# A change to a kernel

A Trainium2 kernel in raw Bass. Each change is traced through the code before it is run; then its result is given, and at the end why.

## The inputs

From the reference program:

~~~python
D_MODEL = 2048
BATCH = 1
SEQ = 512
DEPTH = 1
DEC_BATCH = 8
DEC_SEQ = 4
PAST_LEN = 2048
PAGE_SIZE = 128
A_HEADS = 16
A_HEAD_DIM = 64
A_WIDTH = A_HEADS * A_HEAD_DIM
DECAY_RANK = 64
ICLR_RANK = 64
A_COLS = 4 * A_WIDTH + DECAY_RANK + ICLR_RANK
GN_EPS = 64e-5
B_HEADS = 16
B_KV_HEADS = 4
B_GROUP = B_HEADS // B_KV_HEADS
B_HEAD_DIM = 64
B_WIDTH = B_HEADS * B_HEAD_DIM
B_KV_WIDTH = B_KV_HEADS * B_HEAD_DIM
B_COLS = 2 * B_WIDTH + 6 * B_KV_WIDTH + 3 * B_HEADS
CMP_BLOCK = 32
CMP_STRIDE = 16
SEL_BLOCK = 64
N_SELECT = 16
N_LOCAL = 2
WINDOW = 512
Q_BLOCK = 128
SEL_Q_BLOCK = 16
FORCED_SCORE = 1e4
ATTN_SCALE = B_HEAD_DIM ** -0.5
IN_COLS = A_COLS + B_COLS + 2 * D_MODEL
RMS_EPS = 1e-6
NEG = -1e30
kernel_name = 'hybrid_rwkv7_nsa_step'
~~~

The reference program's inputs, by name, type and shape:

~~~text
x_prompt: float32 [1, 512, 2048]
x_sample: float32 [8, 4, 2048]
cache_cmp_kv: float32 [1, 160, 128, 2, 4, 64]
cache_sel_kv: float32 [1, 160, 128, 2, 4, 64]
cache_win_kv: float32 [1, 8, 512, 2, 4, 64]
state_rwkv: float32 [1, 8, 16, 64, 64]
state_shift: float32 [1, 8, 4224]
page_table: int32 [8, 16]
norm_in: float32 [1, 2048]
w_in: float32 [1, 2048, 11952]
mu_shift: float32 [1, 4224]
w0: float32 [1, 1024]
w_up: float32 [1, 64, 1024]
a0: float32 [1, 1024]
a_up: float32 [1, 64, 1024]
k_k: float32 [1, 1024]
k_a: float32 [1, 1024]
r_k: float32 [1, 16, 64]
gn_w: float32 [1, 1024]
gn_b: float32 [1, 1024]
cmp_pos_k: float32 [1, 32, 64]
cmp_pos_v: float32 [1, 32, 64]
w_cmp_k: float32 [1, 64, 64]
w_cmp_v: float32 [1, 64, 64]
w_pa: float32 [1, 1024, 2048]
w_pb: float32 [1, 1024, 2048]
w_o: float32 [1, 2048, 2048]
norm_out: float32 [2048]
~~~

## The kernel

This version passes the check below. Parts that the changes do not touch are left out, as marked.

~~~python
from contextlib import ExitStack
import numpy as np
import concourse.bass as bass
from concourse import mybir
F32 = mybir.dt.float32
F32R = mybir.dt.float32r
I32 = mybir.dt.int32
ALU = mybir.AluOpType
ACT = mybir.ActivationFunctionType
AX = mybir.AxisListType
P = 128
D_MODEL = 2048
KD = D_MODEL // P
SEQ, DEC_B, DEC_T = 512, 8, 4
NS = DEC_B * DEC_T
NT = SEQ + NS
# ... lines 17 to 23 left out
COL_Q, COL_GB, COL_C, COL_S, COL_W = 4224, 5248, 6272, 6784, 7296
COL_GATE = 7808
N_GATE = 48
ROW_M = COL_GATE + P
N_ROWS = ROW_M + 2 * D_MODEL
# ... lines 29 to 66 left out
class Shared:
    def __init__(self, nc, A, ctx):
# ... lines 69 to 74 left out
        self.ident = sb("ident", [P, P])
# ... lines 76 to 87 left out
        sem = nc.alloc_semaphore
        self.nc, self.A, self.T, self.acc = nc, A, T, acc
# ... lines 90 to 129 left out
    def evacuate(self, act, s, dst, scale=1.0):
# ... lines 131 to 133 left out
CH = 64
# ... lines 135 to 137 left out
STRIDE = 16
(MU, W0, A0, KK_K, KA, RK, GNW, GNB) = (0, 4, 5, 6, 7, 8, 9, 10)
N_PAR = 12
LAST_TOKENS = slice(SEQ - 1, NT, 4)
# ... lines 142 to 197 left out
def rwkv(nc, A, T, block):
    place, done_at, out_at, held, bank_of = job_tables()
    with ExitStack() as ctx:
        sb = lambda name, shape: ctx.enter_context(nc.sbuf_tensor(name, shape, F32))
        sem = nc.alloc_semaphore
        bank = ctx.enter_context(nc.psum_tensor("rbank", [P, 4, 512], F32))
        W, acc = T.W.stage(0, FRONT_CHUNKS), T.W.acc
        ident, xh, xl = T.ident, T.xh, T.xl
        epsg, eps = sb("epsg", [P, 1]), sb("eps", [P, 1])
        with ExitStack() as early:
            own = lambda name, shape: early.enter_context(nc.sbuf_tensor(name, shape, F32))
            xT = own("xT", [P, KD, NT])
            sq, rs = [own(f"sq{j}", [P, NT]) for j in range(2)], own("rs", [P, NT])
            g_in, ones = own("g_in", [P, KD]), own("ones", [P, P])
# ... lines 212 to 215 left out
        G = sb("G", [P, 2, NCH, P])
# ... lines 217 to 244 left out
        consts, wup_in = sem("r_consts"), [sem(f"r_wup{j}") for j in range(2)]
# ... lines 246 to 264 left out
        def _(sp):
            for q in range(4):
                sp.dma_start(xT[:, 4 * q:4 * q + 4, :], A["xT"][:, 4 * q:4 * q + 4, :]).then_inc(x_in, 16)
                if q == 0:
                    sp.dma_start(g_in[:, :], A["g_in"]).then_inc(g_ld, 16)
# ... lines 270 to 272 left out
            sp.dma_start(ident[:, :], A["ident"]).then_inc(consts, 16)
            sp.wait_ge(xl_ready, KD)
            for dst, src in ((headsum, "headsum"), (headmean, "headmean"), (mask, "rmask"), (lora_mu, "lora_mu"),
                             (lora_shift, "lora_shift"), (par, "par"), (shift, "shift")):
                sp.dma_start(dst[:], A[src]).then_inc(consts, 16)
# ... lines 278 to 293 left out
        def _(pool):
            nc.gpsimd.memset(ones[:, :], 1.0).then_inc(ones_set, 1)
            stores = [0]
            def background(upto):
                while stores[0] < len(plain) and (plain[stores[0]] + 1) * PIECES <= upto:
# ... lines 299 to 301 left out
                    pool.dma_start(A["uT"][c * P:c * P + P, :], T.ub[n % 2][:, :]).then_inc(stored[n % 2], 16)
                    stores[0] += 1
            def send_tail(i, p):
                taken(pool, (i, "tail"))
                of = lambda name, rows: A[name][rows, 0:4 * A_WIDTH].rearrange("a (f p c) -> a f p c", f=4, p=8)[:, :, p, :]
                pool.dma_start(of("p_shift", slice(0, 1)), tail[0:1, :, :]).then_inc(tail_sent, 16)
                pool.dma_start(of("s_shift", slice(0, DEC_B)), tail[1:N_LAST, :, :]).then_inc(tail_sent, 16)
# ... lines 309 to 348 left out
        def _(dve):
# ... lines 350 to 358 left out
            for k in range(KD + 1):
                if k < KD:
                    stt(out=xT[:, k, :], in0=xT[:, k, :], scalar=g_in[:, k:k + 1], in1=rs[:, :],
# ... lines 362 to 382 left out
            dve.wait_ge(consts, 16 * N_CONST)
# ... lines 384 to 442 left out
            def normal_pieces(i):
                def inverse(q):
                    if q == 0:
                        dve.wait_ge(std_ready, i)
                    cols = slice(q * P, (q + 1) * P)
# ... lines 448 to 457 left out
            for i in range(8):
# ... lines 459 to 484 left out
                def g_quarter(q):
                    dve.wait_ge(pe_jobs, done_at[i, f"G{q}"])
                    src = bank[:, bank_of[i, f"G{q}"], :].rearrange("p (n c) -> p n c", c=P)
                    tt(G[:, q % 2, 4 * (q // 2):4 * (q // 2) + 4, :], src,
# ... lines 489 to 525 left out
                for n in range(NCH):
# ... lines 527 to 542 left out
                    for h, hp in enumerate((slice(0, CH), slice(CH, P))):
                        dst, src = there[hp, h * CH:(h + 1) * CH], bank[hp, bank_of[i, f"S{n}"], 0:CH]
                        if n:
                            last = stt(out=dst, in0=src, scalar=last_p[hp], in1=Sd[hp, h * CH:(h + 1) * CH],
                                       op0=ALU.mult, op1=ALU.add)
                        else:
                            last = ts(dst, src, last_p[hp], None, ALU.mult)
# ... lines 550 to 560 left out
        def _(act):
# ... lines 562 to 608 left out
            def out(i, name, dst, src=None, func=ACT.Copy, **kw):
                background(place[i, name])
                act.wait_ge(pe_jobs, done_at[i, name])
                f(dst, bank[:, bank_of[i, name], :] if src is None else src, func, **kw).then_inc(ev_act, 1)
# ... lines 613 to 620 left out
            def head_zw(i, p):
# ... lines 622 to 624 left out
                out(i, "zw", two(sw), bank[:, b:b + 2, 0:HALF], ACT.Sigmoid, bias=par[:, p, W0:W0 + 1])
            def head_za(i, p):
                b = bank_of[i, "za"]
                out(i, "za", two(a), bank[:, b:b + 2, 0:HALF], ACT.Sigmoid, bias=par[:, p, A0:A0 + 1])
# ... lines 629 to 676 left out
            for i in range(8):
# ... lines 678 to 705 left out
                f(gate[:, :], u4[:, G_, 0:SEQ], ACT.Sigmoid).then_inc(gate_ready, 1)
# ... lines 707 to 737 left out
        def _(pe):
# ... lines 739 to 757 left out
            def last_rows(i, name, fields):
                job(i, name)
                for n, src in enumerate(fields):
                    ins = nc.tensor.transpose(bank[0:N_LAST, bank_of[i, name], n * P:(n + 1) * P], src, ident[:, :])
                done(ins)
            def head(name, i, p):
                job(i, name)
                if name in ("zw", "za"):
                    if name == "zw":
                        pe.wait_ge(wup_in[p % 2], 16 * (p // 2 + 1))
                    rows = slice(0, HD) if name == "zw" else slice(HD, P)
                    for h in range(2):
                        ins = mm(bank[:, bank_of[i, name] + h, 0:HALF], wup[p % 2][rows, :],
                                 lora[rows, h * HALF:(h + 1) * HALF], start=True, stop=True)
# ... lines 772 to 774 left out
                else:
# ... lines 776 to 780 left out
                    for f, t in enumerate(parts):
                        ins = nc.tensor.transpose(bank[0:NS, bank_of[i, name], f * P:(f + 1) * P], t, ident[:, :])
                done(ins)
            H = (slice(0, CH), slice(CH, P))
# ... lines 785 to 792 left out
            def state_out(i):
                job(i, "S_out", (i - 1, f"S{NCH - 1}"))
                done(nc.tensor.transpose(bank[:, bank_of[i, "S_out"], 0:P], S[NCH % 2][:, :], ident[:, :]))
            background(40)
            pe.wait_ge(consts, 16 * N_CONST)
# ... lines 798 to 803 left out
            for i in range(8):
                background(place[i, "N"])
                pe.wait_ge(operands, i + 1)
                def bk_turned(name, n0):
                    job(i, name)
                    for n in range(4):
                        ins = nc.tensor.transpose(bank[:, bank_of[i, name], n * P:(n + 1) * P],
                                                  BK[:, n0 + n, :, :].rearrange("p a c -> p (a c)"), ident[:, :])
                    done(ins)
                def v_turned(name, n0):
                    job(i, name)
                    for n in range(4):
                        c = V_ * NT + (n0 + n - 1) * CH
                        ins = nc.tensor.transpose(bank[:, bank_of[i, name], n * P:(n + 1) * P],
                                                  u_flat[:, c:c + P], ident[:, :])
# ... lines 819 to 859 left out
                both("kk_tok", KK, lambda hp, n: ident[hp, hp])
# ... lines 861 to 926 left out
def rest(nc, A, T, block):
# ... lines 928 to 930 left out
    CMP = [s for s in KV if ORDER[s] < 53]
    with ExitStack() as ctx:
        sb = lambda name, shape: ctx.enter_context(nc.sbuf_tensor(name, shape, F32))
        ps = lambda name, shape: ctx.enter_context(nc.psum_tensor(name, shape, F32))
        sem = nc.alloc_semaphore
# ... lines 936 to 951 left out
        table_in, rows_in, consts = sem("b_table"), [sem(f"b_rows{j}") for j in range(2)], sem("b_consts")
# ... lines 953 to 970 left out
        def _(sp):
# ... lines 972 to 978 left out
            for h in range(W.h0, W.h1):
# ... lines 980 to 989 left out
                if h == W.h0:
                    for dst, src in ((pos_s, "pos_s"), (pos_w, "pos_c"), (wbd, "wbd"), (w_kv, "w_kv")):
                        sp.dma_start(dst[:], A[src]).then_inc(consts, 16)
            T.end(sp, None, 0)
        @block.gpsimd
        def _(pool):
            enter(pool)
            for s in KV:
                f = s - FIRST
                pool.wait_ge(full_ev, f + 1)
                src = u_tok[f % 2]
                pool.dma_start(A["u_tok"][:, :, (f + 1) * P:(f + 2) * P], src[:, :, :]).then_inc(tok_out[f % 2], 16)
                if f < 12:
                    dst = A[("p_cmp", "p_sel", "p_win")[f // 4]].rearrange("(t p) c -> p t c", p=P)
                    pool.dma_start(dst[:, :, f % 4 * P:(f % 4 + 1) * P], src[:, :, :]).then_inc(tok_out[f % 2], 16)
# ... lines 1005 to 1015 left out
        def _(act):
            f = nc.scalar.activation
            def evacuate(s):
# ... lines 1019 to 1031 left out
                if s not in CMP:
                    act.dma_start(A["uT"][c * P:c * P + P, :], dst).then_inc(stored[n % 4], 16)
# ... lines 1034 to 1076 left out
        def _(dve):
# ... lines 1078 to 1083 left out
            def weighted(s, pos, src, dst):
                for half in range(2):
                    w = pos[:, half, s:s + 1]
                    if s == 0:
                        chained(v.tensor_scalar(dst(half), src, w, None, ALU.mult))
                    else:
                        dve.wait_ge(chain, count[0] - 1)
                        chained(stt(out=dst(half), in0=src, scalar=w, in1=dst(half), op0=ALU.mult, op1=ALU.add))
            def shifted(out, by_page):
                dve.wait_ge(chain, count[0])
                c0, c1 = (by_page(C[half]) for half in range(2))
# ... lines 1095 to 1102 left out
            def sample_step(b, s):
                if s == 0:
                    if b == 0:
                        enter(dve)
                        dve.wait_ge(consts, 64)
                    dve.wait_ge(rows_in[b % 2], 16 * N_PAGES * (b // 2 + 1))
                weighted(s, pos_s, X[b % 2][:, :, s, :], lambda half: C[half][:, :].rearrange("p (q x) -> p q x", q=N_PAGES))
# ... lines 1110 to 1117 left out
            def prompt_step(k, s):
# ... lines 1119 to 1121 left out
                src = cpX[:, 2 * k:2 * k + 2, 0:SEQ].rearrange("p g (n s) -> p g n s", s=STRIDE)[:, :, :, s]
                weighted(s, pos_w[:, k], src, lambda half: C[half][:, 0:2 * N].rearrange("p (g n) -> p g n", g=2))
# ... lines 1124 to 1138 left out
        def _(pe):
            mm = nc.tensor.matmul
            def transposes(s):
# ... lines 1142 to 1149 left out
                src = cpX[:, CMP.index(s), :] if s in CMP else ub[store_at[s] % 4][:, :]
                nc.tensor.transpose(tps[0:NS, 0:P], src[:, SEQ:NT], T.ident[:, :])
                for t in range(4):
                    ins = nc.tensor.transpose(tpf[f % 2][:, t, :], src[:, t * P:(t + 1) * P], T.ident[:, :])
                ins.then_inc(full_tp, 1)
            def product(b):
# ... lines 1156 to 1158 left out
                else:
                    pe.wait_ge(consts, 64)
# ... lines 1161 to 1167 left out
                else:
                    pe.wait_ge(pooled_ready, b + 1)
                    x, k, v = pooled[b % 2], slice(0, HD), slice(HD, P)
                    for g2, rows in enumerate((k, v)):
                        mm(ps_c[rows, 0:2, :], w_kv[k, :], x[k, g2:G_KV:2, :], start=True, stop=True)
# ... lines 1173 to 1186 left out
def rwkv_samples(nc, A, ctx):
    sb = lambda name, shape: ctx.enter_context(nc.sbuf_tensor(name, shape, F32))
    sem = nc.alloc_semaphore
# ... lines 1190 to 1217 left out
    def act_before(act):
# ... lines 1219 to 1221 left out
        f(gate[:, :, :], g, ACT.Sigmoid).then_inc(act_done, 1)
# ... lines 1223 to 1326 left out
def attend_prompt(nc, A, T, block):
    place, done_at, out_at, bank_of, held = prompt_jobs()
    with ExitStack() as ctx:
        sb = lambda name, shape: ctx.enter_context(nc.sbuf_tensor(name, shape, F32))
        sem = nc.alloc_semaphore
# ... lines 1332 to 1340 left out
        S, PT = ([sb(f"a_{n}{j}", [P, 2, SEQ]) for j in range(2)] for n in ("S", "PT"))
# ... lines 1342 to 1364 left out
        def load_row(eng, w):
# ... lines 1366 to 1368 left out
            for k in range(2):
                eng.dma_start(q[j][k * HD:(k + 1) * HD, :], A["uT"][row:row + HD, 0:SEQ]).then_inc(row_in[j], 16)
# ... lines 1371 to 1373 left out
        def _(sp):
            def load_keys(g):
                j = g % 2
                dma = lambda dst, src: sp.dma_start(dst, src).then_inc(keys_in[j], 16)
                dma(kcT[j][:, :], A["kcT"][DEC_B, g // 2, (g % 2) * HD:(g % 2 + 1) * HD, 0:N_CMP_PAD])
                for k, col in enumerate((COL_S, COL_W)):
                    dma(kT[j][k * HD:(k + 1) * HD, :], A["uT"][col + g * HD:col + (g + 1) * HD, 0:SEQ])
            def load_values(g):
                j = g % 2
                dma = lambda dst, src: sp.dma_start(dst, src).then_inc(values_in[j], 16)
# ... lines 1384 to 1430 left out
        def _(act):
            f = nc.scalar.activation
            highs, evacs = [W.h0 + 2], [W.s0]
            def evacuate(s):
# ... lines 1435 to 1440 left out
                act.dma_start(A["uT"][c * P:c * P + P, :], T.ub[n % 2][:, :]).then_inc(stored[n % 2], 16)
# ... lines 1442 to 1482 left out
            f(gates[:, :, :], gates[:, :, :], ACT.Sigmoid).then_inc(gates_ready, 1)
# ... lines 1484 to 1584 left out
        def _(pe):
# ... lines 1586 to 1607 left out
            def row_turned(w):
                b = job("CT", w)
                pe.wait_ge(c_exp, N_TILE * (w + 1))
                done(nc.tensor.transpose(b[:, 0:P], Sc[w % 2][:, :, :].rearrange("p t n -> p (t n)"), T.ident[:, :]))
            def score(u):
                w, t = divmod(u, N_TILE)
                banks = [job(f"S{k}", u) for k in range(2)]
                for k, rows in enumerate((slice(0, HD), slice(HD, P))):
                    done(mm(banks[k][:, 0:keys(t)], q[w % 2][rows, t * P:(t + 1) * P], kT[w // REP % 2][rows, 0:keys(t)],
                            start=True, stop=True))
            def turn(u):
                t = u % N_TILE
                for k in range(2):
                    b = job(f"T{k}", u)
                    pe.wait_ge(exp_done, 2 * u + k + 1)
                    for n in range(t + 1):
                        ins = nc.tensor.transpose(b[:, n * P:(n + 1) * P], S[u % 2][:, k, n * P:(n + 1) * P], T.ident[:, :])
# ... lines 1625 to 1691 left out
def attend_samples(nc, A, T, block):
    order, place, done_at, out_at, bank_of, held = sample_jobs()
    W = T.W.stage(PROMPT_CHUNKS, N_CHUNK)
    with ExitStack() as ctx:
        sb = lambda name, shape: ctx.enter_context(nc.sbuf_tensor(name, shape, F32))
        sem = nc.alloc_semaphore
# ... lines 1698 to 1718 left out
        table_in, bias_in, consts, q_in = sem("d_table_in"), sem("d_bias_in"), sem("d_consts"), sem("d_q_in")
# ... lines 1720 to 1776 left out
        def _(pool):
# ... lines 1778 to 1785 left out
            for dst, src in ((overlap, "overlap"), (gsum, "gsum"), (selc, "selc"), (lower, "lower"), (gmask, "gmask")):
                pool.dma_start(dst[:], A[src]).then_inc(consts, 16)
# ... lines 1788 to 1800 left out
        def _(act):
            f = nc.scalar.activation
            loads, highs, evacs = [W.h0 + 4], [W.h0 + 2], [W.s0]
            def evacuate(s):
# ... lines 1805 to 1810 left out
                act.dma_start(A["uT"][c * P:c * P + P, :], T.ub[n % 2][:, :]).then_inc(stored[n % 2], 16)
# ... lines 1812 to 1827 left out
            def out(job, dst, src):
                background(place[job])
                act.wait_ge(pe_jobs, done_at[job])
                f(dst, src, ACT.Copy).then_inc(ev_act, 1)
# ... lines 1832 to 1849 left out
            for g2 in range(2):
                for gp in range(2):
                    row = COL_Q + (2 * gp + g2) * REP * HD
                    act.dma_start(q_raw[g2 * HD:(g2 + 1) * HD, gp, :, :],
                                  A["uT"][row:row + REP * HD, SEQ:NT].rearrange("(r d) n -> d r n", r=REP)).then_inc(q_in, 16)
            for k, col in enumerate((COL_W, COL_S)):
                act.dma_start(kN[:, k, :, :], A["uT"][col:col + 2 * P, SEQ:NT].rearrange("(g p) n -> p g n", g=2)).then_inc(q_in, 16)
# ... lines 1857 to 1862 left out
            for g2 in range(2):
                rows = slice(g2 * HD, (g2 + 1) * HD)
                for gp in range(2):
                    ins = f(q[rows, :, gp, g2 * 16:(g2 + 1) * 16].rearrange("p b (t r) -> p b t r", r=REP),
                            q_raw[rows, gp, :, :].rearrange("p r (b t) -> p b t r", t=DEC_T), ACT.Copy)
            ins.then_inc(q_ready, 1)
            f(tok_gates[:, :], tok_gates[:, :], ACT.Sigmoid).then_inc(gates_ready, 1)
# ... lines 1870 to 1906 left out
        def _(dve):
# ... lines 1908 to 1954 left out
            dve.wait_ge(consts, 16 * N_CONSTS)
# ... lines 1956 to 2001 left out
        def _(pe):
# ... lines 2003 to 2008 left out
            rows = lambda b2, gp: slice(b2 * HD + gp * 32, b2 * HD + gp * 32 + 32)
            PAIRS = [(b2, gp) for b2 in range(2) for gp in range(2)]
            keys_of = lambda u, b2: kU[u % N_RING][:, b2, :, :]
            def small(b, bp):
                pe.wait_ge(kc_in, 32 * (bp + 1))
                for b2, gp in PAIRS:
                    at = 2 * bp + b2
                    mm(b[rows(b2, gp), 0:P], q[:, at, gp, :], kC[:, b2, gp, :], start=True, stop=True)
                    for k in range(2):
                        c = P + k * DEC_T
                        ins = mm(b[rows(b2, gp), c:c + DEC_T], q[:, at, gp, :], kN[:, k, gp, at * DEC_T:(at + 1) * DEC_T],
                                 start=True, stop=True)
                return ins
            def scores(b, bp, u):
                pe.wait_ge(k_in[u % N_RING], arrivals(u))
                for b2, gp in PAIRS:
                    if u % N_UNIT == 0:
                        rhs = keys_of(u, b2).rearrange("p c n -> p (c n)")[:, gp * WINDOW:(gp + 1) * WINDOW]
                        out = b[rows(b2, gp), :]
                    else:
                        rhs = keys_of(u, b2)[:, :, gp * P:(gp + 1) * P]
                        out = b[rows(b2, gp), :].rearrange("p (a k) -> p a k", k=PAGE)
                    ins = mm(out, q[:, 2 * bp + b2, gp, :], rhs, start=True, stop=True)
                return ins
            def turn(b, bp, n):
# ... lines 2034 to 2037 left out
                for k in range(4):
                    a = 512 * n + k * P
                    ins = nc.tensor.transpose(b[:, k * P:(k + 1) * P], S[:, a:a + P], T.ident[:, :])
                return ins
            def values(b, bp, n):
# ... lines 2043 to 2046 left out
                for c in range(4):
                    for b2, gp in PAIRS:
                        ins = mm(b[rows(b2, gp), c0:c0 + P], PT[u % 3][:, c, rows(b2, gp)],
# ... lines 2050 to 2052 left out
                    pe.wait_ge(vcn_in, 64 * (bp + 1))
                    ins = new_values(b, 0)
                return ins
            def new_values(b, k):
                for b2, gp in PAIRS:
                    c0 = P * (1 - k)
                    ins = mm(b[rows(b2, gp), c0:c0 + P], PTn[:, k, rows(b2, gp)], vN[:, b2, 1 - k, gp * P:(gp + 1) * P],
                             start=False, stop=True)
                return ins
            def last_values(b, bp):
                taken(pe, ("ptc", bp))
                new_values(b, 1)
                for b2, gp in PAIRS:
                    ins = mm(b[rows(b2, gp), 2 * P:3 * P], PTc[bp % 2][:, rows(b2, gp)], vC[:, b2, gp, :], start=True, stop=True)
                return ins
            background(SAMPLE_START)
            enter(pe)
            pe.wait_ge(gates_ready, 1)
            for bp in range(N_BP):
                ins = mm(bank[:, BANK_A, bp * N_GATE:(bp + 1) * N_GATE], spread[:, bp, :], tok_gates[:, :], start=True, stop=True)
            ins.then_inc(gates_spread, 1)
            pe.wait_ge(consts, 16 * N_CONSTS)
            pe.wait_ge(q_ready, 1)
            pe.wait_ge(gates_set, 1)
            for job in order:
                name, bp = job
                background(place[job])
                if held[job] is not None:
                    taken(pe, held[job])
                b = bank[:, bank_of[job], :]
                if name == "sm":
                    ins = small(b, bp)
                elif name == "ptc":
                    pe.wait_ge(c_norm, bp + 1)
                    ins = nc.tensor.transpose(b[:, 256:256 + P], Sc[:, :], T.ident[:, :])
                elif name == "imp":
                    taken(pe, ("ptc", bp))
                    ins = mm(b[:, 384:384 + N_SEL], PTc[bp % 2][:, :], overlap[:, :], start=True, stop=True)
                elif name == "imp2":
                    taken(pe, ("imp", bp))
                    ins = mm(b[:, 448:448 + N_SEL], gsum[:, :], imp[:, :], start=True, stop=True)
                elif name in ("W", "K0", "K1", "K2", "K3"):
                    ins = scores(b, bp, KEYS.index(job))
                elif name in ("TW", "T0", "T1", "T2", "T3"):
                    ins = turn(b, bp, ("TW", "T0", "T1", "T2", "T3").index(name))
                elif name == "Tn":
                    pe.wait_ge(n_exp, bp + 1)
                    for k in range(2):
                        ins = nc.tensor.transpose(b[0:DEC_T, k * P:(k + 1) * P], Sn[bp % 2][:, k, :], T.ident[:, :])
                elif name == "Pn":
                    ins = last_values(b, bp)
                else:
                    ins = values(b, bp, ("PW", "P0", "P1", "P2", "P3").index(name))
                ins.then_inc(pe_jobs, 1)
            background(SAMPLE_PIECES)
        T.n_ended, T.pe_end = 4, (W.half_done, W.h1)
KW = A_WIDTH // P
N_OUT = D_MODEL // P
def merge_and_out(nc, A):
    with ExitStack() as ctx:
        sb = lambda name, shape, dt=F32: ctx.enter_context(nc.sbuf_tensor(name, shape, dt))
        sem = nc.alloc_semaphore
        o_lo = sb("m_o_lo", [P, KD, NT], F32R)
        w = [sb(f"m_w{j}", [P, KD, P]) for j in range(2)]
        w_hi, w_lo = ([sb(f"m_w_{n}{j}", [P, KD, P], F32R) for j in range(2)] for n in ("hi", "lo"))
        gates = [sb(f"m_gates{j}", [P, 2, NT]) for j in range(2)]
        prod = sb("m_prod", [P, 2, NT])
        xr, sq = (sb("m_" + n, [P, 2, NT]) for n in ("xr", "sq"))
        oa_s, ob_s = (t[0:NS, :, :].rearrange("p a n -> p (a n)")[:, 0:1024] for t in (xr, sq))
        ident, ones, g_out, eps = sb("m_ident", [P, P]), sb("m_ones", [P, P]), sb("m_g_out", [P, KD]), sb("m_eps", [P, 1])
        own = lambda stack, name, shape, dt: stack.enter_context(nc.sbuf_tensor(name, shape, dt))
        with ExitStack() as place:
            o_hi = own(place, "m_o_hi", [P, KD, NT], F32R)
            with ExitStack() as upper:
                buf = own(upper, "m_buf", [P, KD * NT], F32)
                o_raw = own(upper, "m_o_raw", [P, KD, NT], F32)
                gT = buf[:, 0:KW * NT].rearrange("p (k n) -> p k n", n=NT)
                ob_tok = buf[:, KW * NT:KW * NT + 4096].rearrange("p (t n) -> p t n", t=4)
                sg = o_raw[:, KW:KD, :]
            m_hi, m_lo = (own(place, "m_m_" + n, [P, KD, NT], F32R) for n in ("hi", "lo"))
        h = own(ctx, "m_h", [P, KD, NT], F32)
        ps = [[ctx.enter_context(nc.psum_tensor(f"m_ps{j}{k}", [P, 2, 512], F32)) for k in range(2)] for j in range(2)]
        sum_sq = ps[0][1]
        g_in, ob_in, oa_in, consts = sem("m_g_in"), sem("m_ob_in"), sem("m_oa_in"), sem("m_consts")
        sig, silu, tps, taken, o_hi_done, o_lo_done = (
            sem("m_" + n) for n in ("sig", "silu", "tps", "taken", "o_hi_done", "o_lo_done"))
        w_in, gates_in, x_in = ([sem(f"m_{n}{j}") for j in range(2)] for n in ("w_in", "gates_in", "x_in"))
        w_hi_done, w_lo_done, mm_done, multiplied, m_sum, m_hi_done, m_lo_done = (
            sem("m_" + n) for n in ("w_hi_done", "w_lo_done", "mm_done", "multiplied", "m_sum", "m_hi_done", "m_lo_done"))
        added, squared, summed, rooted, scaled, sent = (
            sem("m_" + n) for n in ("added", "squared", "summed", "rooted", "scaled", "sent"))
        chain, settled, ones_set, gated = sem("m_chain"), sem("m_settled"), sem("m_ones_set"), sem("m_gated")
        block = ctx.enter_context(nc.Block(no_gpsimd_drain=True))
        two = lambda t: t.rearrange("p (a n) -> p a n", a=2)
        @block.sync
        def _(sp):
            def weights(c, j):
                src = A["w_mo"][bass.ds(c, 1)].rearrange("a p k n -> (a p) k n")
                sp.dma_start(w[j][:, :, :], src).then_inc(w_in[j], 16)
            def merge_gates(c, j):
                src = A["uT"][ROW_M:N_ROWS, :].rearrange("(k c p) n -> c p k n", k=2, p=P)[bass.ds(c, 1)]
                sp.dma_start(gates[j][:, :, :], src.rearrange("a p k n -> (a p) k n")).then_inc(gates_in[j], 16)
            def residual(n, j):
                sp.dma_start(xr[:, j, :], A["xT"][:, bass.ds(n, 1), :].rearrange("p a n -> p (a n)"))\
                    .then_inc(x_in[j], 16)
            sp.dma_start(ob_tok, A["obN"]).then_inc(ob_in, 16)
            sp.dma_start(o_raw[:, 0:KW, 0:SEQ], A["oaT"].rearrange("c p n -> p c n")).then_inc(oa_in, 16)
            for c in range(2):
                weights(c, c)
                merge_gates(c, c)
            with sp.Fori(1, 8) as i:
                for j in range(2):
                    c = i * 2 + j
                    sp.wait_ge(w_lo_done, c - 1)
                    weights(c, j)
                    sp.wait_ge(multiplied, c + 1)
                    merge_gates(c, j)
            for c in (N_OUT, N_OUT + 1):
                sp.wait_ge(w_lo_done, c - 1)
                weights(c, c % 2)
            for n in range(2):
                residual(n, n)
            with sp.Fori(9, 16) as i:
                for j in range(2):
                    c = i * 2 + j
                    sp.wait_ge(w_lo_done, c - 1)
                    weights(c, j)
                    sp.wait_ge(added, c - 1 - N_OUT)
                    residual(c - N_OUT, j)
        @block.gpsimd
        def _(pool):
            nc.gpsimd.memset(ones[:, :], 1.0).then_inc(ones_set, 1)
            for q in range(4):
                pool.wait_ge(scaled, 4 * q + 4)
                pool.dma_start(A["yT"][:, 4 * q:4 * q + 4, :], h[:, 4 * q:4 * q + 4, :]).then_inc(sent, 16)
            pool.wait_ge(sent, 64)
# ... lines 2189 to 2205 stand in the diff
                f(w_hi[j][:, :, :], w[j][:, :, :], ACT.Copy).then_inc(w_hi_done, 1)
            act.wait_ge(w_in[0], 16)
            f(w_hi[0][:, :, :], w[0][:, :, :], ACT.Copy).then_inc(w_hi_done, 1)
            for c in range(KW):
                act.wait_ge(taken, c + 1)
                f(o_hi[:, c, :], o_raw[:, c, :], ACT.Copy)
                f(o_hi[:, KW + c, :], o_raw[:, KW + c, :], ACT.Copy).then_inc(o_hi_done, 1)
            with act.Fori(0, 8) as i:
                for j in range(2):
                    c = i * 2 + j
                    act.wait_ge(gates_in[j], i * 16 + 16)
                    f(gates[j][:, :, :], gates[j][:, :, :], ACT.Sigmoid).then_inc(gated, 1)
                    high_part(c + 1, 1 - j)
                    act.wait_ge(m_sum, c + 1)
                    f(m_hi[:, bass.ds(c, 1), :].rearrange("p a n -> p (a n)"), prod[:, 0, :], ACT.Copy)\
                        .then_inc(m_hi_done, 1)
            def square(c, j):
                n = c - N_OUT
                act.wait_ge(added, n + 1)
                act.wait_ge(summed, n + 1)
                src = h[:, n, :] if isinstance(c, int) else h[:, bass.ds(n, 1), :].rearrange("p a n -> p (a n)")
                f(sq[:, j, :], src, ACT.Square).then_inc(squared, 1)
            with act.Fori(8, 15) as i:
                for j in range(2):
                    c = i * 2 + j
                    high_part(c + 1, 1 - j)
                    square(c, j)
            high_part(31, 1)
            square(30, 0)
            square(31, 1)
            act.wait_ge(summed, 2 + N_OUT)
            f(two(prod[:, 0, :]), sum_sq[:, :, 0:HALF], ACT.Sqrt, bias=eps[:, 0:1], scale=1.0 / D_MODEL).then_inc(rooted, 1)
        @block.vector
        def _(dve):
            v = nc.vector
            link = same_engine(dve, chain)
            link(v.memset(eps[:, :], RMS_EPS))
            dve.sem_inc(multiplied, 2)
            def low_part(c, j):
# ... lines 2245 to 2254 stand in the diff
                for k in (c, KW + c):
                    ins = v.tensor_tensor(o_lo[:, k, :], o_raw[:, k, :], o_hi[:, k, :].bitcast(F32), ALU.subtract)
                ins.then_inc(o_lo_done, 1)
            for c in range(KW):
                dve.wait_ge(tps, c + 1)
                p = ps[c % 2]
                v.tensor_tensor(o_raw[:, KW + c, 0:SEQ], p[0][:, 0, :], gT[:, c, 0:SEQ], ALU.mult)
                v.tensor_tensor(o_raw[:, KW + c, SEQ:NT], p[1][:, 0, 0:NS], gT[:, c, SEQ:NT], ALU.mult)
                v.tensor_copy(o_raw[:, c, SEQ:NT], p[1][:, 0, NS:2 * NS]).then_inc(taken, 1)
                if c:
                    o_low(c - 1)
            o_low(KW - 1)
            dve.wait_ge(o_lo_done, KW)
            link.restart()
            with dve.Fori(0, 8) as i:
                for j in range(2):
                    c = i * 2 + j
                    low_part(c + 1, 1 - j)
                    dve.wait_ge(mm_done, c + 2)
                    dve.wait_ge(gated, c + 1)
                    for k in range(2):
                        ins = v.tensor_tensor(two(prod[:, k, :]), ps[j][k][:, :, 0:HALF], two(gates[j][:, k, :]), ALU.mult)
                    ins.then_inc(multiplied, 1)
                    dve.wait_ge(multiplied, c + 3)
                    v.tensor_tensor(prod[:, 0, :], prod[:, 0, :], prod[:, 1, :], ALU.add).then_inc(m_sum, 1)
                    dve.wait_ge(m_hi_done, c + 1)
                    one = lambda t: t[:, bass.ds(c, 1), :].rearrange("p a n -> p (a n)")
                    v.tensor_tensor(one(m_lo), prod[:, 0, :], one(m_hi).bitcast(F32), ALU.subtract).then_inc(m_lo_done, 1)
                    dve.wait_ge(m_lo_done, c + 1)
            def add_residual(c, j):
                n = c - N_OUT
                dve.wait_ge(mm_done, c + 2)
                dve.wait_ge(x_in[j], (n - j) * 8 + 16)
                dst = h[:, n, :] if isinstance(c, int) else h[:, bass.ds(n, 1), :].rearrange("p a n -> p (a n)")
                v.tensor_tensor(two(dst), ps[j][0][:, :, 0:HALF], two(xr[:, j, :]), ALU.add).then_inc(added, 1)
            with dve.Fori(8, 15) as i:
                for j in range(2):
                    c = i * 2 + j
                    low_part(c + 1, 1 - j)
                    add_residual(c, j)
            low_part(31, 1)
            add_residual(30, 0)
            add_residual(31, 1)
            dve.wait_ge(rooted, 1)
            link(v.reciprocal(prod[:, 1, :], prod[:, 0, :]))
            dve.wait_ge(consts, 32)
            dve.wait_ge(squared, N_OUT)
            for k in range(N_OUT):
                v.scalar_tensor_tensor(out=h[:, k, :], in0=h[:, k, :], scalar=g_out[:, k:k + 1], in1=prod[:, 1, :],
                                       op0=ALU.mult, op1=ALU.mult).then_inc(scaled, 1)
        @block.tensor
        def _(pe):
            mm = nc.tensor.matmul
            pe.sem_inc(mm_done, 1)
            pe.sem_inc(summed, 2)
            pe.wait_ge(consts, 32)
            pe.wait_ge(ob_in, 16 * 10)
            for c in range(KW):
                if c >= 2:
                    pe.wait_ge(taken, c - 1)
                p = ps[c % 2]
                cols = slice(c * P, (c + 1) * P)
                for t in range(4):
                    nc.tensor.transpose(p[0][:, 0, t * P:(t + 1) * P], ob_tok[:, t, cols], ident[:, :])
                mm(p[1][:, 0, 0:NS], ob_s[:, cols], ident[0:NS, 0:NS], start=True, stop=True)
                mm(p[1][:, 0, NS:2 * NS], oa_s[:, cols], ident[0:NS, 0:NS], start=True, stop=True).then_inc(tps, 1)
            pe.wait_ge(o_lo_done, KW)
            def product(out, j, tiles, x_hi, x_lo):
                parts = ((w_hi[j], x_hi), (w_hi[j], x_lo), (w_lo[j], x_hi))
                for k in tiles:
                    for n, (a, x) in enumerate(parts):
                        for half in range(2):
                            ins = mm(out[:, half, 0:HALF], a[:, k, :], x[:, k, half * HALF:(half + 1) * HALF],
                                     start=(k == tiles[0] and n == 0), stop=(k == tiles[-1] and n == 2))
                return ins
            with pe.Fori(0, 8) as i:
                for j in range(2):
                    c = i * 2 + j
                    pe.wait_ge(w_lo_done, c + 1)
                    pe.wait_ge(multiplied, c + 1)
                    pe.sem_inc(settled, 1)
                    product(ps[j][0], j, range(KW), o_hi, o_lo)
                    product(ps[j][1], j, range(KW, KD), o_hi, o_lo).then_inc(mm_done, 1)
            pe.wait_ge(m_lo_done, N_OUT)
            pe.wait_ge(ones_set, 1)
            def square_sum(n, j):
                pe.wait_ge(squared, n + 1)
                pe.sem_inc(settled, 1)
                for half in range(2):
                    ins = mm(sum_sq[:, half, 0:HALF], ones[:, :], sq[:, j, half * HALF:(half + 1) * HALF],
                             start=(isinstance(n, int) and n == 0), stop=(isinstance(n, int) and n == N_OUT - 1))
                ins.then_inc(summed, 1)
            def y_chunk(c, j):
                pe.wait_ge(w_lo_done, c + 1)
                if isinstance(c, int) and c < N_OUT + 2:
                    pe.wait_ge(multiplied, 2 + N_OUT)
                else:
                    pe.wait_ge(added, c - 1 - N_OUT)
                pe.sem_inc(settled, 1)
                product(ps[j][0], j, range(KD), m_hi, m_lo).then_inc(mm_done, 1)
            y_chunk(16, 0)
            y_chunk(17, 1)
            square_sum(0, 0)
            with pe.Fori(9, 16) as i:
                for j in range(2):
                    c = i * 2 + j
                    y_chunk(c, j)
                    square_sum(c - N_OUT - 1, 1 - j)
            square_sum(N_OUT - 1, 1)
def program(nc, A):
    with ExitStack() as front:
        before = nc.snapshot_sems()
        T = Shared(nc, A, front)
        with nc.Block(no_gpsimd_drain=True) as block:
            for stage in (rwkv, rest, attend_prompt, attend_samples):
                stage(nc, A, T, block)
        nc.clear_and_free_semaphores(nc.allocated_since(before))
        nc.all_engine_barrier()
    merge_and_out(nc, A)
def laid_out(i):
    w = i["w_in"][0].reshape(KD, P, -1).transpose(1, 0, 2)
    w = np.concatenate([w[:, :, :COL_GATE + N_GATE], np.zeros((P, KD, P - N_GATE), np.float32),
                        w[:, :, COL_GATE + N_GATE:]], axis=2)
    w_all = w.reshape(P, 2, KH, N_CHUNK, P).transpose(3, 1, 0, 2, 4)[ORDER].reshape(2 * N_CHUNK, P, KH, P)
    x = np.concatenate([i["x_prompt"].reshape(SEQ, D_MODEL), i["x_sample"].reshape(NS, D_MODEL)])
    per_channel = lambda v: v.reshape(-1, P).T
    out = {
        "x": x,
        "xT": x.T.reshape(KD, P, NT).transpose(1, 0, 2),
        "g_in": per_channel(i["norm_in"][0]),
        "w_all": w_all,
        "par": np.concatenate([i["mu_shift"][0][:4 * A_WIDTH].reshape(4, 8, P).transpose(1, 2, 0)]
                              + [i[n][0].reshape(8, P, 1) for n in ("w0", "a0", "k_k", "k_a", "r_k", "gn_w", "gn_b")]
                              + [np.zeros((8, P, 1), np.float32)], axis=2).transpose(1, 0, 2),
        "wup": np.concatenate([i["w_up"][0], i["a_up"][0]]).reshape(P, 8, P).transpose(1, 0, 2),
        "lora_mu": i["mu_shift"][0][4 * A_WIDTH:].reshape(P, 1),
        "shift": i["state_shift"][0][:, :4 * A_WIDTH].reshape(DEC_B, 4, 8, P).transpose(3, 2, 1, 0),
        "lora_shift": i["state_shift"][0][:, 4 * A_WIDTH:].T,
        "stab": np.stack([np.repeat(i[n][0].reshape(16, HD), DEC_B, axis=0)
# ... lines 2394 to 2413 left out
        "g_out": per_channel(i["norm_out"][0] if i["norm_out"].ndim > 1 else i["norm_out"]),
# ... lines 2415 to 2417 left out
def constants():
# ... lines 2419 to 2457 left out
    return {
        "ident": np.eye(P, dtype=np.float32),
# ... lines 2460 to 2467 left out
_SCRATCH = [("uT", (N_ROWS, NT)), ("u_tail", (33, 62 * P)), ("u_tok", (P, 4, 14 * P)),
# ... lines 2469 to 2490 left out
    A = {}
    for name, a in arrays.items():
        arrays[name] = a = np.ascontiguousarray(a)
        A[name] = nc.dram_tensor(f"in_{name}", a.shape, mybir.dt.from_np(a.dtype), kind="ExternalInput").ap()
    for name, shape in _OUTS:
        A[name] = nc.dram_tensor(f"out_{name}", shape, F32, kind="ExternalOutput").ap()
    for name, shape in _SCRATCH:
        A[name] = nc.dram_tensor(f"tmp_{name}", shape, F32, kind="Internal").ap()
# ... lines 2499 to 2505 left out
~~~

## The check

Each version is built for the chip and then run in the instruction-level simulator with its race detector on. The run must end, and the outputs must be finite and agree with the reference within bounds. A version can fail by a data race, a semaphore race, a deadlock, NaN or inf, wrong values, a read of memory that it has not written, or a refusal by the build. The simulator fills memory that was never written with NaN and refuses most reads of bytes that still belong to an earlier tile.

## Change 1, to the kernel above

~~~diff
--- before.py
+++ after.py
@@ -2189,17 +2189,20 @@
         @block.scalar
         def _(act):
             f = nc.scalar.activation
-            act.dma_start(gT, A["uT"][COL_GB:COL_GB + 1024, :].rearrange("(c p) n -> p c n", p=P)).then_inc(g_in, 16)
-            for dst, src in ((ident, "ident"), (g_out, "g_out")):
-                act.dma_start(dst[:, :], A[src]).then_inc(consts, 16)
+            act.dma_start(ident[:, :], A["ident"]).then_inc(consts, 16)
             act.dma_start(oa_s[:, :].rearrange("n (h d) -> n h d", h=16), A["oS"].rearrange("h n d -> n h d"))\
                 .then_inc(ob_in, 16)
             for b in range(DEC_B):
                 src = A["obS"][b // 2, (b % 2) * HD:(b % 2 + 1) * HD, :].rearrange("(g t r) d -> t g (r d)", g=G_KV, t=DEC_T)
                 act.dma_start(ob_s[b * DEC_T:(b + 1) * DEC_T, :].rearrange("n (g x) -> n g x", g=G_KV), src)\
                     .then_inc(ob_in, 16)
-            act.wait_ge(g_in, 16)
-            f(sg, gT, ACT.Sigmoid).then_inc(sig, 1)
+            for q in range(2):
+                rows = slice(COL_GB + 512 * q, COL_GB + 512 * (q + 1))
+                act.dma_start(gT[:, 4 * q:4 * q + 4, :], A["uT"][rows, :].rearrange("(c p) n -> p c n", p=P)).then_inc(g_in, 16)
+            act.dma_start(g_out[:, :], A["g_out"]).then_inc(consts, 16)
+            for q in range(2):
+                act.wait_ge(g_in, 16 * (q + 1))
+                f(sg[:, 4 * q:4 * q + 4, :], gT[:, 4 * q:4 * q + 4, :], ACT.Sigmoid).then_inc(sig, 1)
             def high_part(c, j):
                 act.wait_ge(w_in[j], (c - j) * 8 + 16)
                 act.wait_ge(mm_done, c)
@@ -2245,10 +2248,12 @@
                 dve.wait_ge(w_hi_done, c + 1)
                 v.tensor_tensor(w_lo[j][:, :, :], w[j][:, :, :], w_hi[j][:, :, :].bitcast(F32), ALU.subtract)\
                     .then_inc(w_lo_done, 1)
-            dve.wait_ge(sig, 1)
-            v.tensor_tensor(gT, gT, sg, ALU.mult).then_inc(silu, 1)
+            for q in range(2):
+                dve.wait_ge(sig, q + 1)
+                half = slice(4 * q, 4 * q + 4)
+                v.tensor_tensor(gT[:, half, :], gT[:, half, :], sg[:, half, :], ALU.mult).then_inc(silu, 1)
             low_part(0, 0)
-            dve.wait_ge(silu, 1)
+            dve.wait_ge(silu, 2)
             dve.wait_ge(oa_in, 16)
             def o_low(c):
                 dve.wait_ge(o_hi_done, c + 1)
~~~

### Trace

1. The diff, in order.
   - Scalar queue: the single `gT` load (`g_in` +16) leaves the front. `ident` stays first (`consts` +16), followed by the `oa_s` load and eight `ob_s` loads (`ob_in`).
   - Scalar queue: two half loads of `gT[:, 4q:4q+4, :]` follow, each `g_in` +16, and then the `g_out` load (`consts` +16).
   - Scalar compute: one Sigmoid over `sg` becomes two, behind `act.wait_ge(g_in, 16 * (q + 1))`, each `sig` +1.
   - Vector: one product becomes two, behind `sig >= q + 1`, each `silu` +1. The later wait becomes `silu >= 2`.

2. Shapes of the half loads. `gT` is `buf[:, 0:KW * NT]` viewed as [128, 8, 544]. With q = 0 the rows are 5248 to 5760, and `(c p) n -> p c n` gives [128, 4, 544] into chunks 0 to 3. With q = 1 the rows are 5760 to 6272, into chunks 4 to 7. The end, 6272, equals `COL_GB + 1024`. Together the halves cover exactly the old bytes, in the old layout. Each is a DRAM to SBUF transfer with partitions in dim 0, so the operands are legal.

3. Do `ident` and `g_out` still arrive before use? PE does `pe.wait_ge(consts, 32)` before its transposes, and 32 is the sum of both loads. Vector waits for 32 before reading `g_out`. Neither wait sits at an intermediate count, so splitting the two issues changes only the time. PE now starts no earlier than the `g_out` load lands; nothing that load needs depends on PE. This closes.

4. `ob_in`: one load from the sync queue, one for `oa_s`, eight for `ob_s`, ten in all. `pe.wait_ge(ob_in, 16 * 10)` asks for the full 160. The count is untouched and still a full total.

5. `sig` and `silu`. Scalar increments `sig` to 1 and then 2, from two Sigmoids on one engine, whose queue the Trainium skill on PSUM calls strict FIFO. Vector trip q = 0 waits for 1, reads `sg[:, 0:4]` and `gT[:, 0:4]`, and writes `gT[:, 0:4]`. Trip q = 1 waits for 2 and touches 4:8. The second Sigmoid reads `gT[:, 4:8]` while the first product may be writing `gT[:, 0:4]`: the bytes are disjoint. The second product follows `sig` = 2, so it follows the second Sigmoid. `silu` reaches 2 after both products, and `dve.wait_ge(silu, 2)` precedes every read of `gT` in the loop over c. That same wait precedes the overwriting of `o_raw[:, KW + c, ...]`, which is `sg`. No hole opens here.

6. Can the reordering hang? Scalar issues its loads with no wait among them, and then waits only for `g_in`, which its own earlier DMAs raise. Afterwards comes the first `high_part`, unchanged. Vector waits for `sig`, then `low_part(0, 0)` waits for `w_hi_done`, which Scalar gives after its Sigmoids. No cycle.

7. Is `g_in` counted soundly? Both half loads are issued back to back:
   `act.dma_start(gT[:, 4 * q:4 * q + 4, :], ...).then_inc(g_in, 16)`
   for q = 0 and q = 1, with nothing between them that waits for the first. Then q = 0 does `act.wait_ge(g_in, 16)`. Up to 32 increments can be in flight at that wait. The Trainium skill on DMA says that each participating engine adds its own 1 when its share lands, and that two DMAs in flight on one semaphore let a later DMA's early completions fill the count of an earlier one. It also says that completion is not FIFO per issuing engine.

8. Numbers for step 7. The slowest dimension is 128 partitions on the SBUF side. The DRAM side, as p c n, also leads with 128, so k = 16 engines each. Suppose ten engines have finished load 0 and six of them have also finished load 1. Then `g_in` = 16 and the wait passes, although six engines' shares of chunks 0 to 3 have not landed. The Sigmoid over `gT[:, 0:4, :]` would read partitions still being written.

9. Does something else order load 0 before that Sigmoid? Between the issues and the wait stands only the `g_out` load, issued and not awaited. The wait for 32 comes at q = 1, after the first Sigmoid has been issued. The first product depends only on `sig` = 1. Nothing closes the gap. Before the change `g_in` had a single load of 16 and a single wait for 16, so the ambiguity is new.

10. How do the neighbouring streams count? `w_in`, `gates_in` and `x_in` in this stage are one semaphore per slot j. At the start `weights(0, 0)` and `weights(1, 1)` are both in flight, on different semaphores. A later load of slot j is issued only behind `w_lo_done`, whose producer has waited for the slot's previous arrival. `sent` and `ob_in` are awaited only at their totals. In the printed lines of this stage, `g_in` is the only semaphore with an intermediate wait under two loads in flight.

11. Other memory. `oa_s` and `ob_s` live in `xr` and `sq`, and their loads move only in time. The first `residual` writes to `xr` still come behind `w_lo_done` waits deep in the product stage, unchanged. No space grows.

12. Weighing. Shapes, coverage, `sig`, `silu` and `consts` hold. What remains is the wait for `g_in` at 16, which increments from either half load can meet. That is a property of the program and not of one schedule, so a detector over semaphores should report it. The unordered access of `gT` follows from it and ranks behind. The doubt is whether the detector treats same-queue loads as ordered. The forecast is a semaphore race at `g_in`.

Verdict before the run: it fails with a semaphore race (chance of passing: 20 in 100).

### Result

The version failed with a semaphore race.

~~~text
SemaphoreRace: Activation (I-29503) waits for semaphore $100 m_g_in >= 16, which can be met by Activation (I-29499) (incremented it to 16) and also by Activation (I-29500) (incremented it to 32): on hardware the wait may pass after either.
~~~

## Trying a fix

Step 7 found it: I-29503 is the q = 0 wait for `m_g_in` >= 16, and I-29499 and I-29500 are the two half loads of `gT`, counted to 16 and 32. A repair needs one semaphore per half; no other printed wait of this stage shares the slip.

~~~diff
--- before.py
+++ after.py
@@ -2134,5 +2134,5 @@
         ps = [[ctx.enter_context(nc.psum_tensor(f"m_ps{j}{k}", [P, 2, 512], F32)) for k in range(2)] for j in range(2)]
         sum_sq = ps[0][1]
-        g_in, ob_in, oa_in, consts = sem("m_g_in"), sem("m_ob_in"), sem("m_oa_in"), sem("m_consts")
+        g_in, ob_in, oa_in, consts = [sem(f"m_g_in{j}") for j in range(2)], sem("m_ob_in"), sem("m_oa_in"), sem("m_consts")
         sig, silu, tps, taken, o_hi_done, o_lo_done = (
             sem("m_" + n) for n in ("sig", "silu", "tps", "taken", "o_hi_done", "o_lo_done"))
@@ -2199,8 +2199,8 @@
             for q in range(2):
                 rows = slice(COL_GB + 512 * q, COL_GB + 512 * (q + 1))
-                act.dma_start(gT[:, 4 * q:4 * q + 4, :], A["uT"][rows, :].rearrange("(c p) n -> p c n", p=P)).then_inc(g_in, 16)
+                act.dma_start(gT[:, 4 * q:4 * q + 4, :], A["uT"][rows, :].rearrange("(c p) n -> p c n", p=P)).then_inc(g_in[q], 16)
             act.dma_start(g_out[:, :], A["g_out"]).then_inc(consts, 16)
             for q in range(2):
-                act.wait_ge(g_in, 16 * (q + 1))
+                act.wait_ge(g_in[q], 16)
                 f(sg[:, 4 * q:4 * q + 4, :], gT[:, 4 * q:4 * q + 4, :], ACT.Sigmoid).then_inc(sig, 1)
             def high_part(c, j):
~~~

Each half load now raises its own semaphore once, and each Sigmoid waits for that semaphore's full 16, so neither load can fill the other's count. Both loads can stay in flight together. The stage takes one more semaphore, and the earlier stages' semaphores are freed before it starts. `consts` and `ob_in` are awaited at totals, and `sig` and `silu` come from single engines. The remaining risk is a second fault that the first report hid. Chance of passing: 93 in 100.

The patched version passed the check.

The patched version passed, so the two semaphores satisfy the check; it was not run on a chip. The patch cures the fault: each Sigmoid waits for the full 16 of its own half load. Both loads stay in flight together and the split into halves is kept. It adds no order beyond that and costs one more semaphore. The try says that a repair needs one semaphore per half, which is too strong: a wait for all 32 on one `g_in` before the first Sigmoid would also make the count exact, but that Sigmoid would then wait for both halves. The feared second fault did not appear. The printed lines show no other place to mend.

## Why change 1 failed

For a wait for at least a count that the increments of DMAs in flight are to meet, an increment that it did not count is safe only when it is ordered after the wait, or after the increments that the wait counted. The second half load is ordered after neither: it is issued before the first wait, and the Trainium skill on DMA says that completion is not FIFO per issuing engine. A chip could be harmed too; not run there. Before the change, one load and one wait for 16 made the count exact.

The trace in hindsight. The forecast was right. Steps 7 to 9 decided it, and the example in step 8 recounts correctly: 10 + 6 = 16, with six shares missing.

Two steps are false in part. Step 1 says that `ident` "stays first", but before the change the `gT` load stood first and `ident` second, so `ident` becomes first; nothing later rests on this. Step 10 says a later load of slot j "is issued only behind `w_lo_done`, whose producer has waited for the slot's previous arrival". That reason holds for `w_in`. For `gates_in` the ordering wait is `sp.wait_ge(multiplied, c + 1)`, and for `x_in` it is `sp.wait_ge(added, c - 1 - N_OUT)`. The conclusion of step 10 stands.

The result settles the doubt in step 12: the detector does not take the completions of these two loads on one queue as ordered. The patched version passed with only the counting of `g_in` altered.

To carry over. When several DMAs raise one semaphore, check each wait that asks for less than their total. For a wait for at least a count that the increments of DMAs in flight are to meet, every increment that it does not count must be ordered after the wait, or after the increments that it counts; otherwise the wait does not show that the first load has landed.
